# All branch gate projections moved ahead of the attention loop, with new bank bookkeeping and a new home for the transposed compressed probabilities

A Trainium2 kernel in raw Bass, reviewed for correctness before it was run.

## The reference

~~~python
import math
import jax
import jax.numpy as jnp
from jax import lax
import numpy as np
D_MODEL = 1024
BATCH = 1
SEQ = 512
DEPTH = 1
HG_HEADS = 4
HG_DK = 128
HG_DV = 128
HG_K = HG_HEADS * HG_DK
HG_V = HG_HEADS * HG_DV
HG_CHUNK = 64
NSA_HEADS = 8
NSA_KV = 2
NSA_DH = 64
NSA_HPG = NSA_HEADS // NSA_KV
NSA_Q = NSA_HEADS * NSA_DH
NSA_KVW = NSA_KV * NSA_DH
CMP_BLOCK = 32
CMP_STRIDE = 16
CMP_HID = 128
SEL_BLOCK = 64
SEL_TOPK = 8
WINDOW = 512
Q_BLOCK = 128
FORCE_BONUS = 1000.0
REL_BUCKETS = 32
REL_MAX_DIST = 1024
D_FF = 4 * D_MODEL
EPS = 1e-6
NEG_BIG = -1e30
_SPLITS = (HG_K, HG_K, HG_V, HG_V, NSA_Q, NSA_KVW, NSA_KVW, NSA_KVW, NSA_KVW, NSA_KVW, NSA_KVW, 3 * NSA_HEADS, D_MODEL, D_MODEL)
IN_COLS = sum(_SPLITS)
kernel_name = "hybrid_hgrn2_nsa_block"
def rms_norm(x, gain):
    xf = x.astype(jnp.float32)
    xf = xf * lax.rsqrt(jnp.mean(xf * xf, axis=-1, keepdims=True) + EPS)
    return xf.astype(x.dtype) * gain
def rel_bucket(dist):
    max_exact = REL_BUCKETS // 2
    d = jnp.maximum(dist, 0)
    df = jnp.maximum(d, 1).astype(jnp.float32)
    large = max_exact + (jnp.log(df / max_exact) / math.log(REL_MAX_DIST / max_exact) * (REL_BUCKETS - max_exact)).astype(jnp.int32)
    return jnp.where(d < max_exact, d, jnp.minimum(large, REL_BUCKETS - 1))
def masked_softmax(s, valid, axis):
    s = jnp.where(valid, s.astype(jnp.float32), NEG_BIG)
    p = jax.nn.softmax(s, axis=axis)
    return jnp.where(valid, p, 0.0)
def hgrn2_mixer(q, f_logit, i_in, g, lb, out_gain):
    dt = q.dtype
    B, S, _ = q.shape
    nc = S // HG_CHUNK
    z = f_logit.astype(jnp.float32)
    lbf = lb.astype(jnp.float32)
    log_f = jnp.logaddexp(jnp.log(lbf), jnp.log1p(-lbf) + jax.nn.log_sigmoid(z))
    k = (1.0 - lbf) * jax.nn.sigmoid(-z)
    def chunks(t, d):
        return t.astype(jnp.float32).reshape(B, nc, HG_CHUNK, HG_HEADS, d).transpose(1, 0, 3, 2, 4)
    xs = (chunks(q, HG_DK), chunks(k, HG_DK), chunks(log_f, HG_DK), chunks(i_in, HG_DV))
    causal = jnp.tril(jnp.ones((HG_CHUNK, HG_CHUNK), dtype=bool))[:, :, None]
    def step(state, inp):
        qb, kb, gb, vb = inp
        b = jnp.cumsum(gb, axis=2)
        diff = b[:, :, :, None, :] - b[:, :, None, :, :]
        decay = jnp.exp(jnp.where(causal, diff, -jnp.inf))
        scores = jnp.einsum('bhtd,bhsd,bhtsd->bhts', qb, kb, decay)
        o = jnp.einsum('bhtd,bhdv->bhtv', qb * jnp.exp(b), state) + jnp.einsum('bhts,bhsv->bhtv', scores, vb)
        b_last = b[:, :, -1:, :]
        new_state = jnp.exp(b_last[:, :, 0, :, None]) * state + jnp.einsum('bhsd,bhsv->bhdv', kb * jnp.exp(b_last - b), vb)
        return new_state, o
    state0 = jnp.zeros((B, HG_HEADS, HG_DK, HG_DV), jnp.float32)
    _, o = lax.scan(step, state0, xs)
    o = o.transpose(1, 0, 3, 2, 4).reshape(B, S, HG_HEADS, HG_DV)
    o = rms_norm(o, out_gain.astype(jnp.float32)) * jax.nn.silu(g.astype(jnp.float32).reshape(B, S, HG_HEADS, HG_DV))
    return o.reshape(B, S, HG_V).astype(dt)
def nsa_mixer(q, k_c, v_c, k_s, v_s, k_w, v_w, gate_logit, qk_gain, cmp_pos, cmp_w1, cmp_b1, cmp_w2, rel_bias):
    dt = q.dtype
    B, S, _ = q.shape
    G, HPG, DH = NSA_KV, NSA_HPG, NSA_DH
    scale = DH ** -0.5
    q = rms_norm(q.reshape(B, S, G, HPG, DH), qk_gain[0]).transpose(0, 2, 3, 1, 4)
    gates = jax.nn.sigmoid(gate_logit.astype(jnp.float32)).reshape(B, S, G, HPG, 3).transpose(0, 2, 3, 1, 4)
    def heads(t):
        return t.reshape(B, S, G, DH).transpose(0, 2, 1, 3)
    k_s = rms_norm(heads(k_s), qk_gain[2])
    v_s = heads(v_s)
    k_w = rms_norm(heads(k_w), qk_gain[3])
    v_w = heads(v_w)
    n_cmp = (S - CMP_BLOCK) // CMP_STRIDE + 1
    cmp_tok = np.arange(n_cmp)[:, None] * CMP_STRIDE + np.arange(CMP_BLOCK)[None, :]
    def compress(t, j):
        blk = heads(t)[:, :, cmp_tok] + cmp_pos[j]
        blk = blk.reshape(B, G, n_cmp, CMP_BLOCK * DH)
        return jax.nn.gelu(blk @ cmp_w1[j] + cmp_b1[j]) @ cmp_w2[j]
    k_cmp = rms_norm(compress(k_c, 0), qk_gain[1])
    v_cmp = compress(v_c, 1)
    cmp_end = jnp.asarray(cmp_tok[:, -1], jnp.int32)
    n_sel = S // SEL_BLOCK
    sel_start = np.arange(n_sel) * SEL_BLOCK
    overlap = jnp.asarray(((cmp_tok[:, 0][:, None] < sel_start[None, :] + SEL_BLOCK) & (cmp_tok[:, -1][:, None] >= sel_start[None, :])).astype(np.float32))
    sel_start_j = jnp.asarray(sel_start, jnp.int32)
    k_blk = k_s.reshape(B, G, n_sel, SEL_BLOCK, DH)
    v_blk = v_s.reshape(B, G, n_sel, SEL_BLOCK, DH)
    n_top = min(SEL_TOPK, n_sel)
    bi = jnp.arange(B)[:, None, None, None]
    gi = jnp.arange(G)[None, :, None, None]
    g6 = jnp.arange(G)[None, :, None, None, None, None]
    h6 = jnp.arange(HPG)[None, None, :, None, None, None]
    jj = jnp.arange(n_sel, dtype=jnp.int32)
    k_wp = jnp.pad(k_w, ((0, 0), (0, 0), (WINDOW, 0), (0, 0)))
    v_wp = jnp.pad(v_w, ((0, 0), (0, 0), (WINDOW, 0), (0, 0)))
    bias_gh = rel_bias.reshape(REL_BUCKETS, G, HPG).transpose(1, 2, 0)
    def block(qi):
        start = qi * Q_BLOCK
        qb = lax.dynamic_slice_in_dim(q, start, Q_BLOCK, axis=3)
        gb = lax.dynamic_slice_in_dim(gates, start, Q_BLOCK, axis=3)
        t = start + jnp.arange(Q_BLOCK, dtype=jnp.int32)
        dist_c = t[:, None] - cmp_end[None, :]
        s_c = jnp.einsum('bghqd,bgcd->bghqc', qb, k_cmp) * scale + bias_gh[:, :, rel_bucket(dist_c)]
        p_c = masked_softmax(s_c, dist_c >= 0, -1)
        o_c = jnp.einsum('bghqc,bgcd->bghqd', p_c, v_cmp)
        imp = jnp.einsum('bghqc,cj->bgqj', p_c, overlap)
        j_cur = t // SEL_BLOCK
        forced = (jj[None, :] == 0) | (jj[None, :] == j_cur[:, None]) | (jj[None, :] == j_cur[:, None] - 1)
        imp = jnp.where(sel_start_j[None, :] <= t[:, None], imp + FORCE_BONUS * forced, -1.0)
        _, idx = lax.top_k(imp, n_top)
        k_g = k_blk[bi, gi, idx]
        v_g = v_blk[bi, gi, idx]
        pos = idx[..., None] * SEL_BLOCK + jnp.arange(SEL_BLOCK, dtype=jnp.int32)
        dist_s = t[None, None, :, None, None] - pos
        bias_s = bias_gh[g6, h6, rel_bucket(dist_s)[:, :, None]]
        s_s = jnp.einsum('bghqd,bgqnkd->bghqnk', qb, k_g) * scale + bias_s
        p_s = masked_softmax(s_s, (dist_s >= 0)[:, :, None], (-2, -1))
        o_s = jnp.einsum('bghqnk,bgqnkd->bghqd', p_s, v_g)
        kw = lax.dynamic_slice_in_dim(k_wp, start, WINDOW + Q_BLOCK, axis=2)
        vw = lax.dynamic_slice_in_dim(v_wp, start, WINDOW + Q_BLOCK, axis=2)
        key_pos = start - WINDOW + jnp.arange(WINDOW + Q_BLOCK, dtype=jnp.int32)
        dist_w = t[:, None] - key_pos[None, :]
        valid_w = (dist_w >= 0) & (dist_w < WINDOW) & (key_pos[None, :] >= 0)
        s_w = jnp.einsum('bghqd,bgkd->bghqk', qb, kw) * scale + bias_gh[:, :, rel_bucket(dist_w)]
        p_w = masked_softmax(s_w, valid_w, -1)
        o_w = jnp.einsum('bghqk,bgkd->bghqd', p_w, vw)
        return gb[..., 0:1] * o_c + gb[..., 1:2] * o_s + gb[..., 2:3] * o_w
    out = lax.map(block, jnp.arange(S // Q_BLOCK))
    return out.transpose(1, 0, 4, 2, 3, 5).reshape(B, S, NSA_Q).astype(dt)
def setup_inputs(seed: int = 0) -> dict:
    key = jax.random.key(seed)
    ks = jax.random.split(key, 17)
    f32 = jnp.float32
    def nrm(k, shape, scale):
        return jax.random.normal(k, shape, f32) * scale
    def gain(k, shape):
        return 1.0 + 0.02 * jax.random.normal(k, shape, f32)
    return {
        "x": nrm(ks[0], (BATCH, SEQ, D_MODEL), 1.0),
        "rel_bias": nrm(ks[1], (REL_BUCKETS, NSA_HEADS), 0.5),
        "hg_lb_logits": nrm(ks[2], (DEPTH, HG_K), 0.5),
        "norm_mix": gain(ks[3], (DEPTH, D_MODEL)),
        "w_in": nrm(ks[4], (DEPTH, D_MODEL, IN_COLS), D_MODEL ** -0.5),
        "hg_out_gain": gain(ks[5], (DEPTH, HG_DV)),
        "nsa_qk_gain": gain(ks[6], (DEPTH, 4, NSA_DH)),
        "cmp_pos": nrm(ks[7], (DEPTH, 2, CMP_BLOCK, NSA_DH), 0.02),
        "cmp_w1": nrm(ks[8], (DEPTH, 2, CMP_BLOCK * NSA_DH, CMP_HID), (CMP_BLOCK * NSA_DH) ** -0.5),
        "cmp_b1": nrm(ks[9], (DEPTH, 2, CMP_HID), 0.01),
        "cmp_w2": nrm(ks[10], (DEPTH, 2, CMP_HID, NSA_DH), CMP_HID ** -0.5),
        "w_branch_a": nrm(ks[11], (DEPTH, HG_V, D_MODEL), HG_V ** -0.5),
        "w_branch_b": nrm(ks[12], (DEPTH, NSA_Q, D_MODEL), NSA_Q ** -0.5),
        "w_out": nrm(ks[13], (DEPTH, D_MODEL, D_MODEL), D_MODEL ** -0.5),
        "norm_mlp": gain(ks[14], (DEPTH, D_MODEL)),
        "w_up": nrm(ks[15], (DEPTH, D_MODEL, D_FF), D_MODEL ** -0.5),
        "w_down": nrm(ks[16], (DEPTH, D_FF, D_MODEL), 0.5 * D_FF ** -0.5),
    }
def reference(x, rel_bias, hg_lb_logits, norm_mix, w_in, hg_out_gain, nsa_qk_gain, cmp_pos, cmp_w1, cmp_b1, cmp_w2, w_branch_a, w_branch_b, w_out, norm_mlp, w_up, w_down):
    lb_cum = jnp.cumsum(jax.nn.softmax(hg_lb_logits.astype(jnp.float32), axis=0), axis=0)
    lower_bounds = lb_cum - lb_cum[0:1]
    offsets = np.cumsum(_SPLITS)[:-1].tolist()
    for l in range(DEPTH):
        h = rms_norm(x, norm_mix[l])
        (hq, hf, hi, hg, nq, kc, vc, ksl, vsl, kwn, vwn, ngate, gate_a, gate_b) = jnp.split(h @ w_in[l], offsets, axis=-1)
        y_a = hgrn2_mixer(hq, hf, hi, hg, lower_bounds[l], hg_out_gain[l]) @ w_branch_a[l]
        y_b = nsa_mixer(nq, kc, vc, ksl, vsl, kwn, vwn, ngate, nsa_qk_gain[l], cmp_pos[l], cmp_w1[l], cmp_b1[l], cmp_w2[l], rel_bias) @ w_branch_b[l]
        mixed = jax.nn.sigmoid(gate_a) * y_a + jax.nn.sigmoid(gate_b) * y_b
        x = x + mixed @ w_out[l]
        h = rms_norm(x, norm_mlp[l])
        x = x + jnp.square(jax.nn.relu(h @ w_up[l])) @ w_down[l]
    return x
_drawn_inputs = setup_inputs
def setup_inputs(seed=0):
    import zlib
    import numpy as np
    out = dict(_drawn_inputs(seed))
    spreads = {}
    factors = {'norm_mix': 3.583,
     'hg_out_gain': 7.643,
     'nsa_qk_gain': 8.0,
     'cmp_pos': 35.0,
     'cmp_b1': 57.837,
     'norm_mlp': 15.783,
     'rel_bias': 5.58}
    for name, (base, spread) in spreads.items():
        noise = np.random.default_rng([zlib.crc32(name.encode()), seed]).standard_normal(out[name].shape)
        drawn = base * np.exp(spread * noise) if base else spread * noise
        out[name] = jnp.asarray(drawn.astype(out[name].dtype))
    for name, factor in factors.items():
        out[name] = (out[name] * factor).astype(out[name].dtype)
    return out
~~~

## The kernel before

This version passed the check below.

Parts that the change does not touch are left out, as marked.

~~~python
from contextlib import ExitStack
import numpy as np
import concourse.bass as bass
from concourse import mybir
F32 = mybir.dt.float32
F32R = mybir.dt.float32r
U8 = mybir.dt.uint8
ACT = mybir.ActivationFunctionType
ALU = mybir.AluOpType
AX_X = mybir.AxisListType.X
P = 128
D = 1024
S = 512
KT = D // P
ST = S // P
HG = 4
NH = 8
DH = 64
NCMP = 31
FF = 4096
EPS = 1e-6
BIG = 1e30
CW = 1024
NRAW = 4
NSPLIT = 2
LEVELS = [1, 2, 4, 8, 16, 32, 64, 128, 256]
SC_LEVEL = [12, 16, 20, 24, 28, 30, 32]
SC_128 = 32
TW = 640
CHUNKS = [f"{a}{h}" for h in range(HG) for a in "fq"] + [f"i{c}" for c in range(4)]
CHUNKS += ["kc", "vc", "ks", "kw", "nq0", "nq1", "nq2", "nq3", "m0", "m1", "m2"]
CHUNKS += ["g0", "c00", "g1", "c01", "g2", "c10", "g3", "c11"]
CHUNKS += [f"{a}{n}" for a in ("ga", "gb") for n in range(KT)]
CHUNKS += [f"ab{n}" for n in range(KT)] + [f"wo{n}" for n in range(KT)]
N_STRAIGHT = len(CHUNKS)
HALVES = 2
UP_T = FF // P // HALVES
N_CHUNKS = N_STRAIGHT + HALVES * (UP_T + KT * UP_T // KT)
AT = {name: n for n, name in enumerate(CHUNKS)}
FIRST = N_CHUNKS % 4 + 4
POOL_FIRST = N_CHUNKS % 4 + 48
SMALL = 55
N_CONSTS = 6
NT = 32
LAG = 3
VALUES = LAG + 2
GB_AFTER = {1: "gb2", 7: "gb3", 13: "gb4", 19: "gb5", 25: "gb6", 33: "gb7"}
MCOLS = 280
FOLD_KB = 206
NM = [3, 3, 2]
def build_block(nc, xT, w, oh, masks, ident_in, small_in, w2, rel, scratch, skewed, out):
    with ExitStack() as ctx:
        base = (nc.sbuf_base + 31) // 32 * 32
        def at(name, kb, shape, dt=F32):
            return nc.alloc_sbuf_tensor_at(name, shape, dt, offset=base + int(kb * 1024))
        def sem(name):
            return ctx.enter_context(nc.semaphore(name))
        ones = at("ones", 0, [P, P])
        pair_ones = at("pair_ones", 0.5, [P, P])
        ident = at("ident", 1, [P, P])
        mask = at("mask", 1.5, [P, 6 * 256], U8)
        mask_f = at("mask_f", 190.5, [P, 5 * 16 + 32])
# ... lines 63 to 93 left out
        tmp = at("tmp", 188.5, [P, S])
        oblo = at("oblo", 190.5, [P, 4, S], F32R)
        pt_low = [at("pt_low0", 186.5, [P, 2, 2, 256]), at("pt_low1", 198.5, [P, 2, 2, 256])]
        pt_high = [at("pt_high0", 116.5, [P, 2, 4, 256]), at("pt_high1", 178.5, [P, 2, 4, 256])]
        cst = at("cst", 204.5, [P, 384])
        gates = at("gates", 68.5, [P, 2, KT, S])
        bias = at("bias", 100.5, [P, NH, S])
        xf = [at("xf_k", 190.5, [P, 16, 2, 32]), at("xf_v", 144.5, [P, 16, 2, 32])]
        xsp = [at("xsp_k", 194.5, [P, 16, 2, 64], F32R), at("xsp_v", 148.5, [P, 16, 2, 64], F32R)]
        o_ring = at("o_ring", 190.5, [P, 2, S])
        p_ring = at("p_ring", 124.5, [P, 3, 2, S])
        p_last = [at("p_last0", 202.5, [P, S]), at("p_last1", 1.5, [P, S])]
        obhi = at("obhi", 136.5, [P, 4, S], F32R)
        vc = at("vc", 176.5, [P, 2, DH])
        pc = at("pc", 177, [P, 256])
        pcT = [at("pcT0", 98.5, [P, S]), at("pcT1", 205.25, [P, S])]
        x2 = at("x2", 100.5, [P, KT, S])
        uhi = at("uhi", 116.5, [P, UP_T, S], F32R)
        ulo = at("ulo", 148.5, [P, UP_T, S], F32R)
        ghi = at("ghi", 68.5, [P, KT, S], F32R)
        glo = at("glo", 84.5, [P, KT, S], F32R)
        r_ring = at("r_ring", 4.5, [P, 2, S])
        u_ring = at("u_ring", 8.5, [P, 2, S])
        t_ring = at("t_ring", 12.5, [P, 2, S])
        gate3 = cst[:, 0:96].rearrange("p (t c) -> p t c", t=ST)
        sums = cst[:, 96:104].rearrange("p (r g) -> p r g", r=4)
        rinv = cst[:, 112:120].rearrange("p (r g) -> p r g", r=4)
        mins = small[:, 80:88].rearrange("p (r g) -> p r g", r=4)
        mc, sumc, okc = (cst[:, n:n + 8] for n in (136, 144, 160))
        wcs = [cst[:, 152:160], small[:, 96:104]]
        w2_k, w2_v = cst[:, 168:296], cst[:, 296:360]
# ... lines 125 to 133 left out
        bank = [ctx.enter_context(nc.psum_tensor(f"bank{n}", [P, 512], F32)) for n in range(8)]
# ... lines 135 to 149 left out
        gs_raw = sem("gs_raw")
        free = [sem("bank0_read"), sem("bank1_read")]
        stat_in = sem("stat_in")
        stat_out = sem("stat_out")
# ... lines 154 to 184 left out
        pt_ready = [sem("pt_ready0"), sem("pt_ready1")]
        pv_done = [sem("pv_done0"), sem("pv_done1")]
        p_exp, w_ready, ob_hi, ob_lo = (sem(n) for n in ("p_exp", "w_ready", "ob_hi", "ob_lo"))
        gate_sig = sem("gate_sig")
        mix_f, mix_hi, mix_lo = sem("mix_f"), sem("mix_hi"), sem("mix_lo")
        x2_ready, x2_sq, sq_sum = sem("x2_ready"), sem("x2_sq"), sem("sq_sum")
        relu_d, u_t, u_f, u_hi, u_lo = (sem(n) for n in ("relu_d", "u_t", "u_f", "u_hi", "u_lo"))
        y_ready, y_out = sem("y_ready"), sem("y_out")
        users = []
        for h in range(HG):
            users += [f"f{h}", f"q{h}"]
        users = ["stat_x"] + users + ["kc", "vc", "ks", "kw", "st_ks", "nq0", "st_kw", "nq1", "st_q0", "nq2", "st_q1",
                 "nq3", "st_q2", "st_q3", "g0", "g1", "g2", "cmp_k", "g3", "st_kc", "ga0", "st_o0", "cmp_v"]
        for h in range(1, HG):
            users += [f"ga{h}", f"st_o{h}"]
        users += ["ga4", "ga5", "ga6", "ga7", "gb0", "gb1"]
        users += ["pad1"] * (len(users) % 2)
        for n in range(2, KT):
            users += [f"gb{n}", f"pad{n}"]
        N_PADS = sum(name.startswith("pad") for name in users)
        FIRST_PAD = next(name for name in users if name.startswith("pad"))
        users += [f"wo{n}" for n in range(KT)]
        USE = {name: n for n, name in enumerate(users)}
        U0 = len(users)
        def bank_of(name):
            return bank[USE[name] % 2]
        def score_bank(t, g):
            return bank[((2, 3), (1, 7))[t % 2][g]]
        def p_tile(t, g, n):
            return p_ring[:, t % 4, g, 0:n] if t % 4 < 3 else p_last[g][:, 0:n]
        block = ctx.enter_context(nc.Block())
        @block.sync
        def _(sp):
            def load(c, slot):
                sp.dma_start(wraw[:, slot, :], w[c]).then_inc(w_landed[slot], 16)
            for n in range(4):
# ... lines 221 to 228 left out
                for j in range(4):
                    sp.wait_ge(w_split, 4 * i + (FIRST + j - NRAW + 1))
                    load(4 * i + (FIRST + j), (FIRST + j) % NRAW)
        @block.gpsimd
        def _(pool):
            def split(c, raw, two):
                pool.tensor_scalar(whi[:, two, :], wraw[:, raw, :], 1.0, 0.0, ALU.mult, ALU.add).then_inc(w_hi, 1)
                pool.wait_ge(w_hi, c + 1)
                pool.tensor_tensor(wlo[:, two, :], wraw[:, raw, :], whi[:, two, :].bitcast(F32),
                                   ALU.subtract).then_inc(w_split, 1)
            def split_straight(c):
                pool.wait_ge(w_landed[c % NRAW], 16 * (c // NRAW + 1))
                if c >= NSPLIT:
                    pool.wait_ge(w_used, c - NSPLIT + 1)
                split(c, c % NRAW, c % NSPLIT)
            for c in range(AT["gb2"] + 1):
                split_straight(c)
                if c == NSPLIT - 1:
                    for k in range(1, KT, 2):
                        pool.wait_ge(h_hi, k + 1)
                        pool.tensor_tensor(hlo[:, k, :], hf[:, k % 4, :], hhi[:, k, :].bitcast(F32),
                                           ALU.subtract).then_inc(lo_ready[1], 1)
            def scale(t):
                gi, qb = divmod(t, 4)
                i, b = divmod(gi, 2)
                n = (qb + 1) * P
                pool.wait_ge(w_ready, t + 1)
                for g in range(2):
                    p_ = p_tile(t, g, n)
                    c = 3 * (4 * g + i) + 1 + b
                    pool.tensor_scalar(p_, p_, rinv[:, t % 4, g:g + 1], gate3[:, qb, c:c + 1], ALU.mult, ALU.mult
                                       ).then_inc(p_scaled[g], 1)
            for t in range(NT + 2):
                if t in GB_AFTER:
                    split_straight(AT[GB_AFTER[t]] + 1)
                if t < NT:
                    scale(t)
            for c in range(AT["gb7"] + 2, POOL_FIRST):
                split_straight(c)
            with pool.Fori(0, (N_CHUNKS - POOL_FIRST) // 4) as i:
                for j in range(4):
                    c = POOL_FIRST + j
                    pool.wait_ge(w_landed[c % NRAW], 16 * i + 16 * (c // NRAW + 1))
                    pool.wait_ge(w_used, 4 * i + (c - NSPLIT + 1))
                    pool.sem_inc(w_open, 1)
                    split(4 * i + c, c % NRAW, c % NSPLIT)
        @block.tensor
        def _(pe):
            def take(name):
                c = AT[name]
                pe.wait_ge(w_split, c + 1)
                return whi[:, c % NSPLIT, :], wlo[:, c % NSPLIT, :]
            def claim(name):
                n = USE[name]
                if n >= 2:
                    pe.wait_ge(free[n % 2], n // 2)
                return bank[n % 2]
            def three(out_, wh, wl, mh, ml, first, last):
                pe.matmul(out_, wh, mh, start=first, stop=False)
                pe.matmul(out_, wh, ml, start=False, stop=False)
                return pe.matmul(out_, wl, mh, start=False, stop=last)
            def project(name, hi=None, lo=None, each_k=None):
                hi = hhi if hi is None else hi
                lo = hlo if lo is None else lo
# ... lines 293 to 313 left out
            for h in range(HG):
                project(f"f{h}", each_k=h_split if h == 0 else None)
                project(f"q{h}")
            def token_major(names, tiles, cols):
                k = 0
# ... lines 319 to 341 left out
            def own(pair):
                to = None
                for h in (2 * pair, 2 * pair + 1):
                    pe.wait_ge(kq_ready, h + 1)
                    to = sc_bank() if to is None else to
                    for t in range(ST):
                        c = h % 2 * P + 32 * t
                        for j in range(4):
                            at_ = slice(t * P + 32 * j, t * P + 32 * j + 32)
                            last = pe.matmul(to[32 * j:32 * j + 32, c:c + 32], k_dec[:, h, at_], q_raw[:, h, at_],
                                             start=True, stop=True, skip_group_check=True)
                            if h % 2 and t == ST - 1:
                                last.then_inc(sc_done, 1)
            def near_level(n):
# ... lines 356 to 358 left out
                for h in range(HG):
                    for t in range(ST):
                        c = (4 * h + t) * 16
                        for j in range(4):
                            at_ = slice(t * P + 32 * j, t * P + 32 * j + 32)
                            right = q_dec[:, h, at_].rearrange("p (n two m) -> p n two m", two=2, m=m)
                            last = pe.matmul(to[32 * j:32 * j + 32, c:c + 16].rearrange("p (n m) -> p n m", m=m),
                                             k_dec[:, h, at_], right[:, :, 1, :], start=True, stop=True,
                                             skip_group_check=True)
                            if h == HG - 1 and t == ST - 1:
                                last.then_inc(sc_done, 1)
            def level_32():
                pe.wait_ge(decayed, 6)
                to = sc_bank()
                for h in range(HG):
                    for t in range(ST):
                        c = (4 * h + t) * 32
                        for j in (0, 2):
                            k0 = t * P + 32 * j
                            last = pe.matmul(to[32 * j:32 * j + 32, c:c + 32], k_dec[:, h, k0:k0 + 32],
                                             q_dec[:, h, k0 + 32:k0 + 64], start=True, stop=True, skip_group_check=True)
                            if h == HG - 1 and t == ST - 1:
                                last.then_inc(sc_done, 1)
            def level_64():
# ... lines 383 to 420 left out
            near_level(2)
            project("nq1")
            stat("st_q0", pair_ones[:], sq[:, 0, :])
            near_level(3)
            project("nq2")
            stat("st_q1", pair_ones[:], sq[:, 1, :])
            near_level(4)
            project("nq3")
            stat("st_q2", pair_ones[:], sq[:, 0, :])
            level_32()
            pe.wait_ge(tok_copied, 4)
            parts = token_major(["m0", "m1", "m2"], NM, MCOLS)
            next(parts)
            stat("st_q3", pair_ones[:], sq[:, 1, :])
            level_64()
            next(parts)
            level_128()
            next(parts)
            for _ in parts:
                pass
            def hidden(j, half):
                pe.wait_ge(xc_lo, j + 1)
                take(f"c{j}{half}")
                slot = AT[f"c{j}{half}"] % NSPLIT
                for i in range(8):
                    n = 8 * half + i
# ... lines 447 to 450 left out
            def fold_hidden(j):
# ... lines 452 to 456 left out
                last.then_inc(folded, 1)
            project("g0")
            pe.wait_ge(tok_copied, 8)
            hidden(0, 0)
            level_256((0, 1))
            project("g1")
            level_256((2, 3))
            hidden(0, 1)
            project("g2", each_k=lambda k: fold_hidden(0) if k == 2 else None)
            hidden(1, 0)
            pe.wait_ge(gel_ready, 1)
            to = claim("cmp_k")
            pe.matmul(to[:, 0:64], w2_k, gel[0], start=True, stop=True).then_inc(cmp_out, 1)
            project("g3")
            hidden(1, 1)
            stat("st_kc", pair_ones[:], hid[:, 7, :], 64)
# ... lines 473 to 475 left out
            def mixed_values(h):
                to = bank[2 + h]
                for n, (s_t, t0, blk, nb) in enumerate(
                        [(0, 0, 0, 1), (0, 1, 4, 1), (0, 2, 6, 2), (1, 1, 1, 1), (1, 2, 8, 2), (2, 2, 2, 1),
                         (2, 3, 5, 1), (3, 3, 3, 1)]):
# ... lines 481 to 486 left out
            fold_hidden(1)
            project("ga0")
            stat("st_o0", ones[:], sq[:, 0, :])
            pe.wait_ge(csum, 2)
# ... lines 491 to 499 left out
            for h in range(1, HG):
                project(f"ga{h}")
                stat(f"st_o{h}", ones[:], sq[:, h % 2, :])
            def q_tile(h, qb):
                g, i = divmod(h, 4)
                return qn[64 * g:64 * g + 64, i, qb * P:qb * P + P], slice(64 * g, 64 * g + 64)
            project("ga4")
            pe.wait_ge(normed, 6)
            pe.wait_ge(kcn_ready, 1)
# ... lines 509 to 517 left out
                        if i == 3:
                            last.then_inc(cs_done, 1)
            def c_turn(qb):
                pe.wait_ge(cp_scaled, qb + 1)
                if qb:
                    pe.wait_ge(cpT_copied, qb)
                for g in range(2):
                    last = pe.transpose(bank[4][:, g * P:g * P + P], pc[:, g * P:g * P + P], ident[:])
                last.then_inc(cpT_done, 1)
            c_scores(0)
            for qb, name in enumerate(("ga5", "ga6", "ga7", "gb0")):
                project(name)
                c_turn(qb)
                if qb < ST - 1:
                    c_scores(qb + 1)
            project("gb1")
            keys = (ksn, kwn)
            def scores(t):
                gi, qb = divmod(t, 4)
                i, b = divmod(gi, 2)
                n = (qb + 1) * P
                if t == 1:
                    claim(FIRST_PAD)
                for g in range(2):
                    rows = slice(64 * g, 64 * g + 64)
                    if t >= 2:
                        pe.wait_ge(s_shift[g], t - 1)
                    pe.matmul(score_bank(t, g)[:, 0:n], qn[rows, i, qb * P:qb * P + P], keys[b][rows, 0:n],
                              start=True, stop=True).then_inc(s_done[g], 1)
            def turn(t):
                qb = t % 4
# ... lines 549 to 558 left out
            def c_values(i):
# ... lines 560 to 562 left out
                for g in range(2):
                    pe.matmul(bank[6][64 * g:64 * g + 64, :], vc[32 * i:32 * i + 32, g, :],
                              pcT[g][32 * i:32 * i + 32, :], start=True, stop=False, skip_group_check=True)
            def values(gi, half):
                i, b = divmod(gi, 2)
# ... lines 568 to 570 left out
                for kb in range(2 * half + 2):
                    c = P if kb == 2 * half + 1 else 0
                    for g in range(2):
                        last = pe.matmul(bank[6][64 * g:64 * g + 64, 256 * half + c:256 * half + 256],
                                         v_sw[:, kb, b * P + g * 64:b * P + g * 64 + 64], pt[:, g, kb, c:256],
                                         start=False, stop=b == 1 and kb == 2 * half + 1, skip_group_check=True)
                        if kb == 2 * half + 1:
                            last.then_inc(pv_done[g], 1)
            for t in range(NT + VALUES - 1):
                if t < NT:
                    scores(t)
                if LAG <= t < NT + LAG:
                    turn(t - LAG)
                done = t - VALUES
                if done >= 0 and done % 2 == 0:
                    if done % 8 == 0:
                        c_values(done // 8)
                    values(done // 4, done // 2 % 2)
                if t in GB_AFTER:
                    project(GB_AFTER[t])
            pe.wait_ge(oa_lo, HG)
            for g in range(2):
                pe.wait_ge(s_shift[g], NT)
                pe.wait_ge(pt_ready[g], NT)
            for n in range(KT):
                wh, wl = take(f"ab{n}")
                for j, (hi, lo) in enumerate(((oahi, oalo), (obhi, oblo))):
                    if n == 0 and j == 1:
                        pe.wait_ge(ob_lo, ST)
                    if n >= 2:
                        pe.wait_ge(y_read, 2 * (n - 2) + j + 1)
                    to = bank[2 + (2 * n + j) % 4]
                    for k in range(4):
                        c = slice((4 * j + k) * P, (4 * j + k + 1) * P)
                        last = three(to[:], wh[:, c], wl[:, c], hi[:, k, :], lo[:, k, :], k == 0, k == 3)
# ... lines 606 to 608 left out
            for n in range(KT):
                project(f"wo{n}", each_k=mix_split if n == 0 else None)
            def up_tile(c, r, i):
                slot, b = c % NSPLIT, r % 2
                pe.wait_ge(w_split, 4 * i + (c + 1))
                pe.wait_ge(free[b], 2 * i + r // 2)
                for k in range(KT):
                    if c == N_STRAIGHT:
# ... lines 617 to 621 left out
            for half in range(HALVES):
# ... lines 623 to 635 left out
                with pe.Fori(0, KT // 2) as i:
                    for j in range(2):
                        b = (r0 + j) % 2
                        pe.wait_ge(free[b], i + (r0 + j) // 2)
                        for part in range(2):
                            slot = (c0 + 2 * j + part) % NSPLIT
# ... lines 642 to 651 left out
        def _(act):
# ... lines 653 to 663 left out
            def inverse_rms(name, dim, n=S):
# ... lines 665 to 667 left out
                if rs[0] >= 2:
                    act.wait_ge(rs_used, rs[0] - 1)
                link(act.activation(to, bank_of(name)[:, 0:n], ACT.Ln, scale=1.0 / dim, bias=eps))
                act.activation(to, to, ACT.Exp, scale=-0.5).then_inc(rs_ready, 1)
                rs[0] += 1
                return to
# ... lines 674 to 681 left out
            act.wait_ge(bias_line, 2)
            act.activation(line[:], bank[2][0:NH, 0:512], ACT.Copy, scale=-1.0).then_inc(lines_copied, 1)
            act.activation(line2[:], bank[3][0:NH, 0:P], ACT.Copy, scale=-1.0).then_inc(lines_copied, 1)
            act.wait_ge(lines_copied, 2)
            act.dma_start(scratch[:, 0:512], line[:]).then_inc(line_out, 16)
            act.dma_start(scratch[:, 512:TW], line2[:]).then_inc(line_out, 16)
            for h in range(HG):
                act.wait_ge(w_used, AT[f"f{h}"] + 1)
                if h == 0:
                    for parity in range(2):
                        act.wait_ge(lo_ready[parity], KT // 2)
                link(act.activation(e[:, h, :], bank_of(f"f{h}")[:], ACT.Exp, scale=-1.0))
                act.sem_inc(free[USE[f"f{h}"] % 2], 1)
                act.sem_inc(f_exp, 1)
                act.wait_ge(w_used, AT[f"q{h}"] + 1)
                link(act.activation(q_raw[:, h, :], bank_of(f"q{h}")[:], ACT.Copy))
                act.sem_inc(free[USE[f"q{h}"] % 2], 1)
                act.sem_inc(q_copied, 1)
            act.wait_ge(line_out, 32)
            act.dma_start(skewed, bass.AP(tensor=scratch.tensor, offset=P - 1, ap=[[TW, NH], [-1, P], [1, S]])
                          ).then_inc(skew_out, 16)
            act.wait_ge(w_used, AT["i3"] + 1)
            for t in range(ST):
                act.activation(v_i[:, t, :], bank[2 + t][:], ACT.Copy).then_inc(tok_copied, 1)
            squares = [0]
            def raw_and_square(name, raw):
                act.wait_ge(w_used, AT[name] + 1)
                act.activation(raw, bank_of(name)[:], ACT.Copy).then_inc(raw_copied, 1)
                if squares[0] >= 2:
# ... lines 711 to 715 left out
            def blocks(j):
                name = ("kc", "vc")[j]
                act.wait_ge(xf_clear, 1)
                act.wait_ge(w_used, AT[name] + 1)
                raw = bank_of(name)
                for par in range(2):
# ... lines 722 to 727 left out
                act.wait_ge(raw_placed, j + 1)
                act.sem_inc(free[USE[name] % 2], 1)
            def block_high(j):
                act.wait_ge(xc_f, j + 1)
# ... lines 732 to 756 left out
            for n in range(2):
                act.wait_ge(sc_done, SC_128 + n + 1)
                act.activation(sc[:, 2 * n:2 * n + 2, 4:6, :].rearrange("p h b t -> p h (b t)"),
                               bank[6 + n][:].rearrange("p (h t) -> p h t", h=2), ACT.Copy).then_inc(sc_kept[n], 1)
            act.wait_ge(w_used, AT["m2"] + 1)
            for t in range(ST):
                act.activation(v_sw[:, t, :], bank[2 + t][:, 0:256], ACT.Copy)
                act.activation(gate3[:, t, :], bank[2 + t][:, 256:MCOLS], ACT.Exp, scale=-1.0).then_inc(tok_copied, 1)
            def gelu_exp(j):
                act.wait_ge(csum, j + 1)
                act.activation(hid[:, 3 * j + 2, :], hid[:, 3 * j + 1, :], ACT.Exp,
                               scale=-2.0 * 0.7978845608028654).then_inc(cexp, 1)
            def copy_hidden(j):
                act.wait_ge(w_used, AT[f"c{j}1"] + 1)
                if j:
                    act.wait_ge(folded, j)
                act.activation(hraw[:], bank[4 + j][:, 0:256], ACT.Copy).then_inc(hraw_ready, 1)
            def copy_g(h):
                name = f"g{h}"
                act.wait_ge(w_used, AT[name] + 1)
                link(act.activation(gs[:, h, :], bank_of(name)[:], ACT.Copy))
                act.sem_inc(free[USE[name] % 2], 1)
            def copy_256(h):
                act.wait_ge(sc_done, SC_128 + 2 + h + 1)
                act.activation(sc[:, h, 6:10, :].rearrange("p b t -> p (b t)"), bank[6 + h % 2][:],
                               ACT.Copy).then_inc(sc_kept[h % 2], 1)
            def copy_gate(name):
                act.wait_ge(w_used, AT[name] + 1)
                act.activation(gates[:, "ab".index(name[1]), int(name[2]), :], bank_of(name)[:], ACT.Copy
                               ).then_inc(free[USE[name] % 2], 1)
            copy_g(0)
            copy_256(0)
# ... lines 789 to 797 left out
            link(act.activation(hid[:, 7, :], bank_of("cmp_k")[:, 0:64], ACT.Square))
            act.sem_inc(free[USE["cmp_k"] % 2], 1)
            act.sem_inc(stat_in, 1)
            copy_g(3)
# ... lines 802 to 813 left out
            for h in range(HG):
                copy_gate(f"ga{h}")
                inverse_rms(f"st_o{h}", P)
                if h < 2:
                    square_o(h + 2)
                act.wait_ge(oa_f, h + 1)
                act.activation(oahi[:, h, :], o_ring[:, h % 2, :], ACT.Copy).then_inc(oa_hi, 1)
                if h == 0:
                    act.wait_ge(skew_out, 16)
                    act.dma_start(bias[:], skewed.rearrange("h p u -> p h u")).then_inc(bias_in, 16)
            copy_gate("ga4")
            for qb in range(ST):
                act.wait_ge(cs_shift, qb + 1)
                nc_ = 8 * qb + 7
                pcv = pc[:].rearrange("p (h c) -> p h c", h=NH)[:, :, 0:nc_]
                act.activation(pcv, pcv, ACT.Exp, scale=-1.0).then_inc(cp_ready, 1)
                copy_gate(("ga5", "ga6", "ga7", "gb0")[qb])
                act.wait_ge(cpT_done, qb + 1)
                for g in range(2):
                    last = act.activation(pcT[g][:, qb * P:qb * P + P], bank[4][:, g * P:g * P + P], ACT.Copy)
                last.then_inc(cpT_copied, 1)
            copy_gate("gb1")
            def evacuate(t):
                gi, qb = divmod(t, 4)
                act.wait_ge(t_done[0], t + 1)
                if gi >= 2:
                    act.wait_ge(pv_done[0], 2 * (gi - 2) + qb // 2 + 1)
                to = (pt_low, pt_high)[qb // 2][gi % 2]
                c = qb % 2 * P
                act.activation(to[:, 0, 0:qb + 1, c:c + P], bank[4][:, 0:(qb + 1) * P].rearrange("p (k q) -> p k q", q=P),
                               ACT.Copy).then_inc(pt_ready[0], 1)
            def out_high(i):
                for g in range(2):
                    act.wait_ge(pv_done[g], 4 * i + 4)
                act.activation(obhi[:, i, :], bank[6][:], ACT.Copy).then_inc(ob_hi, 1)
            for t in range(NT + VALUES - 1):
                if LAG <= t < NT + LAG:
                    evacuate(t - LAG)
                if t < NT:
                    n = (t % 4 + 1) * P
                    for g in range(2):
                        act.wait_ge(s_shift[g], t + 1)
                        p_ = p_tile(t, g, n)
                        act.activation(p_, p_, ACT.Exp, scale=-1.0, bias=mins[:, t % 4, g:g + 1],
                                       accum_out=sums[:, t % 4, g:g + 1]).then_inc(p_exp, 1)
                if t >= VALUES + 6 and (t - VALUES - 6) % 8 == 0:
                    out_high((t - VALUES - 6) // 8)
                if t in GB_AFTER:
                    copy_gate(GB_AFTER[t])
            act.wait_ge(p_exp, 2 * NT)
            act.dma_start(x2[:], xT).then_inc(x_again, 16)
            for name in ("gb6", "gb7"):
                act.wait_ge(free[USE[name] % 2], USE[name] // 2 + 1)
            for n in range(4):
                g_ = gates[:, n % 2, 4 * (n // 2):4 * (n // 2) + 4, :]
                act.activation(g_, g_, ACT.Sigmoid).then_inc(gate_sig, 1)
            act.preload_act_table_set("natural_log_exp_and_others")
            for n in range(KT):
                act.wait_ge(mix_f, n + 1)
                act.activation(hhi[:, n, :], rstd[:, n % 2, :], ACT.Copy).then_inc(mix_hi, 1)
            for n in range(KT):
                act.wait_ge(x2_ready, n + 1)
                act.activation(ghi[:, n, :], x2[:, n, :], ACT.Copy, scale=g_mlp[:, n:n + 1]).then_inc(h_hi, 1)
                if n >= 2:
                    act.wait_ge(sq_sum, n - 1)
                act.activation(sq[:, n % 2, :], x2[:, n, :], ACT.Square).then_inc(x2_sq, 1)
            outs[0] += 1
            act.wait_ge(stat_out, outs[0])
            link(act.activation(rstd[:, 0, :], bank[2][:], ACT.Ln, scale=1.0 / D, bias=eps))
            act.activation(rstd[:, 0, :], rstd[:, 0, :], ACT.Exp, scale=-1.0).then_inc(rs_ready, 1)
            for half in range(HALVES):
                c0 = N_STRAIGHT + half * 2 * UP_T
# ... lines 886 to 899 left out
        def _(dve):
# ... lines 901 to 905 left out
            def leave(ins, name):
                ins.then_inc(free[USE[name] % 2], 1)
            dve.memset(ones[:], 1.0).then_inc(set_up, 1)
            link(dve.memset(pair_ones[:], 0.0))
# ... lines 910 to 923 left out
            dve.wait_ge(rs_ready, 1)
            dve.sem_inc(free[USE["stat_x"] % 2], 1)
            for k in range(KT):
                if k >= 4:
# ... lines 928 to 1128 left out
            def shift(t, g):
# ... lines 1130 to 1134 left out
                dve.tensor_tensor_reduce(
                    out=p_tile(t, g, n), in0=score_bank(t, g)[:, 0:n], in1=bias[:, 4 * g + gi // 2, S - n:S],
                    scale=1.0, scalar=3.0e38, op0=ALU.add, op1=ALU.min, accum_out=mins[:, t % 4, g:g + 1]
                ).then_inc(s_shift[g], 1)
            def invert(t):
# ... lines 1140 to 1153 left out
                                  ALU.subtract).then_inc(ob_lo, 1)
            for t in range(NT + VALUES):
                if t < NT:
                    shift(t, 0)
                if 1 <= t <= NT:
                    invert(t - 1)
                if t < NT:
                    shift(t, 1)
                if LAG <= t < NT + LAG:
                    evacuate(t - LAG)
                if t >= VALUES + 7 and (t - VALUES - 7) % 8 == 0:
                    out_low((t - VALUES - 7) // 8)
                if t == NT:
                    dve.wait_ge(s_shift[0], NT)
                    dve.wait_ge(s_shift[1], NT)
                    dve.sem_inc(free[1], N_PADS)
            def mix_low(n):
                dve.wait_ge(mix_hi, n + 1)
                dve.tensor_tensor(hlo[:, n, :], rstd[:, n % 2, :], hhi[:, n, :].bitcast(F32),
                                  ALU.subtract).then_inc(mix_lo, 1)
            for n in range(KT):
                dve.wait_ge(gate_sig, 2 if n < 4 else 4)
                dve.wait_ge(w_used, AT[f"ab{n}"] + 1)
                if n >= 2:
                    dve.wait_ge(mix_lo, n - 1)
                for j in range(2):
                    dve.tensor_tensor(gates[:, j, n, :], gates[:, j, n, :], bank[2 + (2 * n + j) % 4][:],
                                      ALU.mult).then_inc(y_read, 1)
                dve.wait_ge(y_read, 2 * n + 2)
                dve.tensor_tensor(rstd[:, n % 2, :], gates[:, 0, n, :], gates[:, 1, n, :], ALU.add).then_inc(mix_f, 1)
                if n:
# ... lines 1185 to 1191 left out
            for n in range(KT):
                dve.wait_ge(w_used, AT[f"wo{n}"] + 1)
                link(dve.tensor_tensor(x2[:, n, :], x2[:, n, :], bank_of(f"wo{n}")[:], ALU.add))
                dve.sem_inc(x2_ready, 1)
# ... lines 1196 to 1205 left out
            for half in range(HALVES):
# ... lines 1207 to 1209 left out
                with dve.Fori(0, UP_T // 4) as i:
                    for j in range(4):
# ... lines 1212 to 1216 left out
                        dve.wait_ge(u_hi, 4 * i + (t0 + j + 1))
                        dve.sem_inc(free[b], 1)
                        dve.tensor_tensor(ulo[:, 4 * i + j, :], u_ring[:, s, :], uhi[:, 4 * i + j, :].bitcast(F32),
                                          ALU.subtract).then_inc(u_lo, 1)
                c0 += UP_T
                r0 += UP_T
                with dve.Fori(0, KT // 2) as i:
                    for j in range(2):
                        b = (r0 + j) % 2
                        dve.wait_ge(w_used, 4 * i + (c0 + 2 * j + 2))
                        if half == 0:
                            dve.tensor_tensor(x2[:, 2 * i + j, :], x2[:, 2 * i + j, :], bank[b][:], ALU.add
                                              ).then_inc(free[b], 1)
                        else:
                            dve.tensor_tensor(x2[:, 2 * i + j, :], x2[:, 2 * i + j, :], bank[b][:], ALU.add
                                              ).then_inc(y_ready, 1)
                            dve.wait_ge(y_ready, 2 * i + (j + 1))
                            dve.sem_inc(free[b], 1)
def make_oh():
    dist = 511 - np.arange(TW)
# ... lines 1237 to 1251 left out
def lay_out(inputs):
    sizes = [512, 512, 512, 512, 512] + [128] * 6 + [24, 1024, 1024]
    offs = np.cumsum([0] + sizes)
    w_in = inputs["w_in"][0]
    hq, hf_, hi, hg, nq, kc, vc, ks, vs, kw, vw, ng, ga, gb = (
        w_in[:, offs[n]:offs[n + 1]] for n in range(14))
    def tiles(m):
        return m.reshape(-1, P, m.shape[1]).transpose(1, 0, 2).reshape(P, -1)
    w = np.zeros((N_CHUNKS, P, CW), np.float32)
    for h in range(4):
        c = slice(h * P, h * P + P)
        w[AT[f"f{h}"]] = tiles(hf_[:, c])
        w[AT[f"q{h}"]] = tiles(hq[:, c])
        w[AT[f"g{h}"]] = tiles(hg[:, c])
        w[AT[f"i{h}"]] = tiles(hi[256 * h:256 * h + 256])
        w[AT[f"nq{h}"]] = tiles(np.concatenate([nq[:, 64 * h:64 * h + 64], nq[:, 256 + 64 * h:320 + 64 * h]], 1))
    for name, m in (("kc", kc), ("vc", vc), ("ks", ks), ("kw", kw)):
        w[AT[name]] = tiles(m)
    m = np.concatenate([vs, vw, ng], 1)
    k = 0
    for n, nk in enumerate(NM):
        w[AT[f"m{n}"], :, 0:nk * MCOLS] = tiles(m[k * P:(k + nk) * P])
        k += nk
    w1 = inputs["cmp_w1"][0]
    for j in range(2):
        for half in range(2):
            w[AT[f"c{j}{half}"]] = tiles(w1[j, 1024 * half:1024 * half + 1024])
    wa, wb, wo = inputs["w_branch_a"][0], inputs["w_branch_b"][0], inputs["w_out"][0]
    pairs = np.arange(512).reshape(2, 4, 64).transpose(1, 0, 2).reshape(-1)
# ... lines 1281 to 1315 left out
def kernel(**inputs):
# ... lines 1317 to 1321 left out
    aps = {n[3:]: nc.dram_tensor(n, a.shape, mybir.dt.from_np(a.dtype), kind="ExternalInput").ap()
           for n, a in arrays.items()}
    scratch = nc.dram_tensor("bias_lines", (NH, TW), F32, kind="Internal").ap()
    skewed = nc.dram_tensor("bias_skewed", (NH, P, S), F32, kind="Internal").ap()
    out = nc.dram_tensor("out", (KT, P, S), F32, kind="ExternalOutput").ap()
# ... lines 1327 to 1330 left out
~~~

## The change

The change computes all eight `gb` gate tiles in one run before the attention loop, instead of slipping `gb2` to `gb7` between score tiles. The Pool splits the weight chunks through `ab1` up front, and the ACT engine copies the gates straight after the projections. The alternation between banks 0 and 1 is rebuilt with one pad per bank before `wo0`. `pcT`, which had borrowed the slot of the last gate, moves with its partner to 4.5–8.5 KB.

~~~diff
--- before.py
+++ after.py
@@ -43,9 +43,8 @@
 N_CONSTS = 6
 NT = 32
 LAG = 3
 VALUES = LAG + 2
-GB_AFTER = {1: "gb2", 7: "gb3", 13: "gb4", 19: "gb5", 25: "gb6", 33: "gb7"}
 MCOLS = 280
 FOLD_KB = 206
 NM = [3, 3, 2]
 def build_block(nc, xT, w, oh, masks, ident_in, small_in, w2, rel, scratch, skewed, out):
@@ -105,9 +104,9 @@
         p_last = [at("p_last0", 202.5, [P, S]), at("p_last1", 1.5, [P, S])]
         obhi = at("obhi", 136.5, [P, 4, S], F32R)
         vc = at("vc", 176.5, [P, 2, DH])
         pc = at("pc", 177, [P, 256])
-        pcT = [at("pcT0", 98.5, [P, S]), at("pcT1", 205.25, [P, S])]
+        pcT = [at("pcT0", 4.5, [P, S]), at("pcT1", 6.5, [P, S])]
         x2 = at("x2", 100.5, [P, KT, S])
         uhi = at("uhi", 116.5, [P, UP_T, S], F32R)
         ulo = at("ulo", 148.5, [P, UP_T, S], F32R)
         ghi = at("ghi", 68.5, [P, KT, S], F32R)
@@ -196,14 +195,12 @@
         users = ["stat_x"] + users + ["kc", "vc", "ks", "kw", "st_ks", "nq0", "st_kw", "nq1", "st_q0", "nq2", "st_q1",
                  "nq3", "st_q2", "st_q3", "g0", "g1", "g2", "cmp_k", "g3", "st_kc", "ga0", "st_o0", "cmp_v"]
         for h in range(1, HG):
             users += [f"ga{h}", f"st_o{h}"]
-        users += ["ga4", "ga5", "ga6", "ga7", "gb0", "gb1"]
-        users += ["pad1"] * (len(users) % 2)
-        for n in range(2, KT):
-            users += [f"gb{n}", f"pad{n}"]
-        N_PADS = sum(name.startswith("pad") for name in users)
-        FIRST_PAD = next(name for name in users if name.startswith("pad"))
+        users += ["ga4", "ga5", "ga6", "ga7"] + [f"gb{n}" for n in range(KT)]
+        users += ["pad0"] * (1 - len(users) % 2) + ["pad1"]
+        FIRST_PAD = "pad1"
+        N_PADS = {b: sum(name.startswith("pad") and n % 2 == b for n, name in enumerate(users)) for b in range(2)}
         users += [f"wo{n}" for n in range(KT)]
         USE = {name: n for n, name in enumerate(users)}
         U0 = len(users)
         def bank_of(name):
@@ -240,9 +237,9 @@
                 pool.wait_ge(w_landed[c % NRAW], 16 * (c // NRAW + 1))
                 if c >= NSPLIT:
                     pool.wait_ge(w_used, c - NSPLIT + 1)
                 split(c, c % NRAW, c % NSPLIT)
-            for c in range(AT["gb2"] + 1):
+            for c in range(AT["ab1"] + 1):
                 split_straight(c)
                 if c == NSPLIT - 1:
                     for k in range(1, KT, 2):
                         pool.wait_ge(h_hi, k + 1)
@@ -257,14 +254,11 @@
                     p_ = p_tile(t, g, n)
                     c = 3 * (4 * g + i) + 1 + b
                     pool.tensor_scalar(p_, p_, rinv[:, t % 4, g:g + 1], gate3[:, qb, c:c + 1], ALU.mult, ALU.mult
                                        ).then_inc(p_scaled[g], 1)
-            for t in range(NT + 2):
-                if t in GB_AFTER:
-                    split_straight(AT[GB_AFTER[t]] + 1)
-                if t < NT:
-                    scale(t)
-            for c in range(AT["gb7"] + 2, POOL_FIRST):
+            for t in range(NT):
+                scale(t)
+            for c in range(AT["ab2"], POOL_FIRST):
                 split_straight(c)
             with pool.Fori(0, (N_CHUNKS - POOL_FIRST) // 4) as i:
                 for j in range(4):
                     c = POOL_FIRST + j
@@ -529,9 +523,10 @@
                 project(name)
                 c_turn(qb)
                 if qb < ST - 1:
                     c_scores(qb + 1)
-            project("gb1")
+            for n in range(1, KT):
+                project(f"gb{n}")
             keys = (ksn, kwn)
             def scores(t):
                 gi, qb = divmod(t, 4)
                 i, b = divmod(gi, 2)
@@ -585,10 +580,8 @@
                 if done >= 0 and done % 2 == 0:
                     if done % 8 == 0:
                         c_values(done // 8)
                     values(done // 4, done // 2 % 2)
-                if t in GB_AFTER:
-                    project(GB_AFTER[t])
             pe.wait_ge(oa_lo, HG)
             for g in range(2):
                 pe.wait_ge(s_shift[g], NT)
                 pe.wait_ge(pt_ready[g], NT)
@@ -831,9 +824,10 @@
                 act.wait_ge(cpT_done, qb + 1)
                 for g in range(2):
                     last = act.activation(pcT[g][:, qb * P:qb * P + P], bank[4][:, g * P:g * P + P], ACT.Copy)
                 last.then_inc(cpT_copied, 1)
-            copy_gate("gb1")
+            for n in range(1, KT):
+                copy_gate(f"gb{n}")
             def evacuate(t):
                 gi, qb = divmod(t, 4)
                 act.wait_ge(t_done[0], t + 1)
                 if gi >= 2:
@@ -857,10 +851,8 @@
                         act.activation(p_, p_, ACT.Exp, scale=-1.0, bias=mins[:, t % 4, g:g + 1],
                                        accum_out=sums[:, t % 4, g:g + 1]).then_inc(p_exp, 1)
                 if t >= VALUES + 6 and (t - VALUES - 6) % 8 == 0:
                     out_high((t - VALUES - 6) // 8)
-                if t in GB_AFTER:
-                    copy_gate(GB_AFTER[t])
             act.wait_ge(p_exp, 2 * NT)
             act.dma_start(x2[:], xT).then_inc(x_again, 16)
             for name in ("gb6", "gb7"):
                 act.wait_ge(free[USE[name] % 2], USE[name] // 2 + 1)
@@ -1165,9 +1157,11 @@
                     out_low((t - VALUES - 7) // 8)
                 if t == NT:
                     dve.wait_ge(s_shift[0], NT)
                     dve.wait_ge(s_shift[1], NT)
-                    dve.sem_inc(free[1], N_PADS)
+                    for b in range(2):
+                        if N_PADS[b]:
+                            dve.sem_inc(free[b], N_PADS[b])
             def mix_low(n):
                 dve.wait_ge(mix_hi, n + 1)
                 dve.tensor_tensor(hlo[:, n, :], rstd[:, n % 2, :], hhi[:, n, :].bitcast(F32),
                                   ALU.subtract).then_inc(mix_lo, 1)
~~~

## The check

The check is the build for the chip, then a run in the instruction-level simulator with its race detector on. The run must end, and the outputs must be finite and agree with the reference within bounds. The ways it can end:

A. it passes
B. a data race: two accesses to the same memory (SBUF, PSUM or DRAM) that nothing orders, a PSUM bank conflict among them
C. a semaphore race: a wait that different increments can meet, or an increment or clear that is not ordered with a wait and can change what the wait sees
D. deadlock or hang: instructions wait on each other for ever, whether the build finds the cycle, the simulator stops, or the run times out
E. NaN or inf turns up in an output or on the way
F. wrong values: finite, but they differ from the reference by more than the check allows
G. a read of memory that was never written or still holds another tile's data, or an access out of bounds
H. the build refuses the kernel: no space, an operand or instruction that the hardware rules do not allow, or a check of the builder such as low-precision accumulation
I. the chip stops the program with an error

## The review, before the run

**Weight stream.** `AT["gb7"]` is 46, `ab1` is 48 and `POOL_FIRST` is 51. The Pool splits 0..48, runs 32 `scale` calls, then splits 49 and 50. Split 48 waits for `w_used >= 47`, which is `gb7` finished on PE, and PE projects `gb7` before any score. No chunk is skipped and no cycle appears. Safe.

**Bank use.** `ga7` is user 41, `gb0..gb7` are 42..49, `pad0` is 50 (bank 0), `pad1` is 51 (bank 1), `wo0` is 52 and `U0` is 60, still even.
- `claim("pad1")` waits for `free[1] >= 25`, which the `gb7` copy supplies.
- `wo0` and `wo1` each wait for 26, reached after DVE adds one per bank. Safe.

**Pad increment on `free[0]`.** Nothing claims `pad0`, and ACT later waits for `free[0] >= 25`. The DVE increment follows scores(1), which follows `free[1] >= 25` from the `gb7` copy. ACT issued and finished the `gb6` copy before that one. The kernel already relies on ACT's completion order, since one `cpT_copied` increment covers two activations. Safe.

**Gate storage.** `gates` covers 68.5–100.5 KB, and `gb7` is 98.5–100.5, the old `pcT0`. Since `gb7` is now written before `c_values` reads `pcT`, `pcT0` had to move.

**New `pcT` at 4.5–8.5 KB.** This place deserves the least trust. The declarations of `hhi`, `hlo`, `wraw`, `whi`, `wlo` and others are not shown, so the occupant must be inferred from a space count.

In the old kernel these stayed live into the attention loop:
- `hhi` and `hlo`: 16 KB each.
- `wraw`: 16 KB.
- `whi` and `wlo`: 8 KB each.
- `qn`, `oahi` and `oalo`: 8 KB each.
- `ksn` and `kwn`: 2 KB each.
- `v_sw`: 4 KB.

They total 96 KB. The visible attention tiles leave 4.5–68.5 (64 KB) and 144.5–176.5 (32 KB), also 96 KB apart from small scraps. So 4.5–8.5 was occupied.

It cannot be the weight buffers, because `r_ring`, `u_ring` and `t_ring` use 4.5–16.5 while the MLP streams weights. `xf_v` and `xsp_v` at 144.5–156.5 are used while `hhi` and `hlo` are still needed. That leaves `hhi` and `hlo` beside the weight buffers in the low 64 KB, with one of them, most likely `hhi`, starting at 4.5. `pcT0` and `pcT1` would then be `hhi[:, 0, :]` and `hhi[:, 1, :]`.

Moving the gates forward does free `hhi` for the attention loop, but `pcT` is written before that:
- PE runs `project(name); c_turn(qb)` for `ga5, ga6, ga7, gb0`, then `gb1..gb7`.
- After `ga5`, ACT waits only for `cpT_done >= 1` and writes `pcT[g][:, 0:128]`.
- PE meanwhile continues to `c_scores(1)` and `project("ga6")`, whose `three(...)` matmuls read all of `hhi`.
- PE next waits for `cpT_copied` in `c_turn(1)`, after the `ga6` matmuls.

Nothing orders ACT's write against PE's `ga6` reads of the same bytes. The Trainium skill's architecture page says that engines run in parallel and only semaphores order them. Even with an order, `ga6` to `gb7` would read probabilities in place of the normalised input, so the gates would be wrong too. Any other candidate occupant (`qn`, `oahi`, `oalo`) is live as well. `pcT` would be safe only if its copies followed the last gate projection.

**Other points.** Later reuse of 4.5–8.5 by the mix and by `r_ring` comes after `c_values(3)` at t=29. Shapes and dtypes of `pcT` are unchanged. Arithmetic order per gate is unchanged. Bank 4 handling in `c_turn` is unchanged.

A 5%, B 80%, C 3%, D 2%, E 1%, F 7%, G 1%, H 1%, I 0%.

Forecast: B

## The result

The version failed with a data race.

~~~text
RaceCondition: Single-core race (core 0)
WRITE(pcT0_100) without proper synchronization with prior op READ(hhi_55) which is PE instruction #1374, but this WRITE is only synchronized with PE instructions through #1365.
Prior Instruction I-2116 :  PE Matmult wait:S[bank0_read]>=20 out=[dt.float32@bank0_set:[[512, 128], [1, 512]]] in=[dt.float32r@hhi_55_set:[[4096, 128], [1, 512]], dt.float32r@wsp_58_set+1024:[[4096, 128], [1, 128]]] start_tensor_calc=True stop_tensor_calc=False tile_size=(128, 128) tile_position=(0, 0) 
Current Instruction I-4349 : ACT Activation wait:S[cpT_done]>=1 out=[dt.float32@pcT0_100_set:[[512, 128], [1, 128]]] in=[dt.float32@bank4_set:[[512, 128], [1, 128]], 0, 1, 0] func=ActivationFunctionType.Copy 
~~~

## The repair

A later version passed the same check. Against the failing version:

~~~diff
--- before.py
+++ after.py
@@ -99,19 +99,19 @@
         bias = at("bias", 100.5, [P, NH, S])
         xf = [at("xf_k", 190.5, [P, 16, 2, 32]), at("xf_v", 144.5, [P, 16, 2, 32])]
         xsp = [at("xsp_k", 194.5, [P, 16, 2, 64], F32R), at("xsp_v", 148.5, [P, 16, 2, 64], F32R)]
         o_ring = at("o_ring", 190.5, [P, 2, S])
         p_ring = at("p_ring", 124.5, [P, 3, 2, S])
         p_last = [at("p_last0", 202.5, [P, S]), at("p_last1", 1.5, [P, S])]
         obhi = at("obhi", 136.5, [P, 4, S], F32R)
         vc = at("vc", 176.5, [P, 2, DH])
         pc = at("pc", 177, [P, 256])
-        pcT = [at("pcT0", 4.5, [P, S]), at("pcT1", 6.5, [P, S])]
+        pcT = [at("pcT0", 142.5, [P, S]), at("pcT1", 205.25, [P, S])]
         x2 = at("x2", 100.5, [P, KT, S])
         uhi = at("uhi", 116.5, [P, UP_T, S], F32R)
         ulo = at("ulo", 148.5, [P, UP_T, S], F32R)
         ghi = at("ghi", 68.5, [P, KT, S], F32R)
         glo = at("glo", 84.5, [P, KT, S], F32R)
         r_ring = at("r_ring", 4.5, [P, 2, S])
         u_ring = at("u_ring", 8.5, [P, 2, S])
         t_ring = at("t_ring", 12.5, [P, 2, S])
         gate3 = cst[:, 0:96].rearrange("p (t c) -> p t c", t=ST)
~~~

## Why

**The fault.** One line of the change causes it:

`pcT = [at("pcT0", 4.5, [P, S]), at("pcT1", 6.5, [P, S])]`

The new home is still in use when `pcT` is first written. The tool names the occupant: the earlier access is `READ(hhi_55)`, a row of 4096 floats (16 KB). `hhi` is the high part of the normalised input, which every gate projection reads by default (`hi = hhi if hi is None else hi`).

**Which instructions collide.** The PE matmul waits for `S[bank0_read]>=20`. `claim` waits for `n // 2` on bank `n % 2`, so it is user 40. Counting the `users` list gives `ga3` 36, `st_o3` 37, `ga4` 38, `ga5` 39, `ga6` 40. The read starts at `hhi` offset 0 with `start_tensor_calc=True`, so it opens the accumulation of `ga6` at k = 0.

The ACT write waits for `S[cpT_done]>=1` and fills 128 columns from offset 0 of `pcT0`. That is the copy with qb = 0 and g = 0.

**Order of events.** PE runs this loop:

- qb = 0: `project("ga5")`, `c_turn(0)`, `c_scores(1)`.
- qb = 1: `project("ga6")`, then `c_turn(1)`.

The last transpose of `c_turn(0)` increments `cpT_done`, so ACT's knowledge of PE ends there, at #1365. The `ga6` matmul is #1374, nine later. That fits eight score matmuls, one per head, in `c_scores(1)`, although that body is partly left out. In the printed code PE's first wait for `cpT_copied` is in `c_turn(1)`, after the `ga6` matmuls. The write and the read are therefore unordered.

**More than a missing wait.** `c_turn(1)` waits for `cpT_copied >= 1` before PE reaches `ga7`. From `ga7` through `gb7`, then, the overwritten part of `hhi` is read after the overwrite every time. A semaphore ahead of the copy could silence the race report at `ga6`, but it would leave those gates computed partly from probabilities. The run stopped at the race, so no wrong output was shown.

**Why `pcT0` had to move at all.** `gates` spans 68.5–100.5 KB, and `gates[:, 1, 7, :]`, the slot of `gb7`, is 98.5–100.5, the old `pcT0`. Before the change, `gb7` came at t = 33, after `c_values(3)` at t = 29 (`done` = 24). After the change, all gates are copied before the loop. `pcT1` at 205.25 had no such conflict.

**The repair.** It edits only the `pcT` line: `pcT0` goes to 142.5 and `pcT1` back to 205.25. `obhi` covers 136.5–144.5, so 142.5 is `obhi[:, 3, :]`. In the printed code `out_high(3)` writes that slice, at t = 35, after `pv_done[g]` reaches 16. The last four of those increments, the sixteenth among them, come from PE after its `c_values(3)`, the last reader of `pcT`. The two uses are ordered, `hhi` is untouched, and the later version passed. This is a cure. The new gate order, the pads, the `N_PADS` dictionary and the Pool's split order stayed as they were and had no part in the failure.

**Not settled.** The declaration of `hhi` is left out. The message proves an overlap between its first 2 KB and the first 512 bytes of `pcT0`; a start at exactly 4.5 KB fits but is inferred. Whether `pcT1` at 6.5 also hit `hhi` was not reported, though it follows: with that overlap the 16 KB of `hhi` must start between 2.5 and 5 KB, and so cover 6.5–8.5. What held 142.5 earlier is also not printed, beyond the pass.

## On a chip

Yes, it would do harm on a chip: `ga6` might read partly overwritten input, and `ga7` and `gb0` to `gb7` would read the overwritten part of `hhi` on every run, giving finite but wrong gates. This rests on the code order and the overlap that the tool reports, and on the Trainium skill's architecture page, which says that engines run in parallel and only semaphores order them; no chip run is shown.

## The review in hindsight

The forecast was right. The deciding step was the space count, which showed 4.5–8.5 KB occupied with `hhi` the likely tenant, joined to the order of the loop: "ACT's write against PE's `ga6` reads of the same bytes". The tool reported that pair, with `bank0_read>=20` identifying `ga6`.

The review also saw that ordering alone would not save the values. Its remark that the move "would be safe only if its copies followed the last gate projection" agrees with the code.

The tenant was reached by elimination and hedged as "most likely". The tool message confirmed the name; the reasoning did not depend on a certain one. Its findings that the pads, the weight stream and the banks were safe are consistent with the later pass, in which those lines were unchanged.

## What to carry to other kernels

When work is moved earlier, list every buffer whose slot was borrowed from that work, and check that the new slot is free from the buffer's first write to its last read, not just during the loop that reads it. Here `hhi` became free for the attention loop, but the first `pcT` copy ran in the middle of the projections that still read `hhi`.
For memory placed by hand, count the live kilobytes against the gaps; where the live tiles fill the gaps, an address that looks free has a tenant. Then ask whether a semaphore would be enough: if later readers still need the old bytes, ordering the write before them does not cure it; the buffer needs another address, or its writes must move after those readers.
